# A change to a kernel

A Trainium2 kernel in raw Bass. Each change is traced through the code before it is run; then its result is given, and at the end why.

## The inputs

From the reference program:

~~~python
D_MODEL = 1024
BATCH = 1
SEQ = 512
DEPTH = 2
GLA_HEADS = 4
GLA_DK = 64
GLA_DV = 128
GLA_GATE_RANK = 16
GLA_GATE_TEMP = 16.0
GLA_CHUNK = 64
NSA_HEADS = 8
NSA_KV_GROUPS = 2
NSA_HPG = NSA_HEADS // NSA_KV_GROUPS
NSA_DH = 64
NSA_CMP_BLOCK = 32
NSA_CMP_STRIDE = 16
NSA_CMP_HIDDEN = 128
NSA_SEL_BLOCK = 64
NSA_TOPN = 16
NSA_WINDOW = 512
NSA_QBLOCK = 128
NSA_BRANCHES = 3
SGU_WIDTH = 2 * D_MODEL
SGU_GROUPS = 8
SGU_CHUNK = 128
FFN_HIDDEN = 4 * D_MODEL
NORM_EPS = 1e-6
NEG_BIG = -1e30
POS_BIG = 1e30
EVEN_PROJ_SIZES = (GLA_HEADS * GLA_DK, GLA_HEADS * GLA_DK, GLA_HEADS * GLA_DV, GLA_GATE_RANK, GLA_HEADS * GLA_DV, NSA_HEADS * NSA_DH, NSA_KV_GROUPS * NSA_DH, NSA_KV_GROUPS * NSA_DH, NSA_KV_GROUPS * NSA_DH, NSA_KV_GROUPS * NSA_DH, NSA_KV_GROUPS * NSA_DH, NSA_KV_GROUPS * NSA_DH, NSA_HEADS * NSA_BRANCHES)
EVEN_PROJ_WIDTH = sum(EVEN_PROJ_SIZES)
EVEN_MIX_WIDTH = GLA_HEADS * GLA_DV + NSA_HEADS * NSA_DH
DEPTH_2 = 1
HEAD_DIM = 64
N_HEADS_B = 4
def setup_inputs(seed=0):
    out = dict(first_inputs(seed))
    for name, value in second_inputs(seed + 1).items():
        if name != "x":
            out[name + "_2"] = value
    return out
def setup_inputs(seed=0):
    import zlib
    import numpy as np
    out = dict(_drawn_inputs(seed))
    spreads = {}
    factors = {'nsa_gate_b': 4.701,
     'o_ln_g': 3.8,
     'o_ln_b': 8.0,
     'b_ada_2': 6.216,
     'norm_mix_2': 8.0,
     'norm_ffn_2': 8.0,
     'norm_final_2': 2.781}
    for name, (base, spread) in spreads.items():
        noise = np.random.default_rng([zlib.crc32(name.encode()), seed]).standard_normal(out[name].shape)
        drawn = base * np.exp(spread * noise) if base else spread * noise
        out[name] = jnp.asarray(drawn.astype(out[name].dtype))
    for name, factor in factors.items():
        out[name] = (out[name] * factor).astype(out[name].dtype)
    return out
~~~

## The kernel

This version passes the check below. Parts that the changes do not touch are left out, as marked.

~~~python
from contextlib import ExitStack
import numpy as np
import concourse.bass as bass
from concourse import mybir
F32 = mybir.dt.float32
F32R = mybir.dt.float32r
I32 = mybir.dt.int32
ALU = mybir.AluOpType
ACT = mybir.ActivationFunctionType
AX = mybir.AxisListType
P = 128
SEQ, D = 512, 1024
NT = SEQ // P
DK = D // P
EPS = 1e-6
NEG = -1e30
TILE = 2048
HD = 64
GQ, GK, GV, GLR, GR, NQ, KC = 0, 256, 512, 1024, 1040, 1552, 2064
KS, VS, KW, VW, NG = 2320, 2448, 2576, 2704, 2832
GLA_HEADS, CH = 4, 64
RANK = 16
NG_COLS = 24
CMP_N, CMP_STRIDE, CMP_BLOCK = 31, 16, 32
FFN = 4096
SGU = 2048
# ... lines 27 to 33 left out
        self.engine, self.semaphore, self.n = engine, semaphore, 0
    def link(self, instruction):
        instruction.then_inc(self.semaphore, 1)
        self.n = self.n + 1
        self.engine.wait_ge(self.semaphore, self.n)
    def enter(self, it, links):
        self.base, self.links = self.n, links
# ... lines 41 to 45 left out
        self.first, self.count, self.unit, self.done, self.per = first, count, unit, done, per
E_IN = ("small", "gq", "gk", "gv0", "kc", "gv1", "nq0", "nq1", "ks_kw", "vs_vw", "gr0", "gr1")
def plan():
    order = [("e_in", len(E_IN), 2), ("e_out", 4, 0),
             ("f0_up0", 6, 2), ("f0_down0", 6, 0), ("f0_up1", 6, 2), ("f0_down1", 6, 0),
             ("f0_up2", 4, 2), ("f0_down2", 4, 0),
             ("o_u0", 2, 2), ("o_v", 8, 2), ("o_u", 6, 2), ("o_out", 8, 0),
             ("f1_up0", 6, 2), ("f1_down0", 6, 0), ("f1_up1", 6, 2), ("f1_down1", 6, 0),
             ("f1_up2", 4, 2), ("f1_down2", 4, 0),
# ... lines 55 to 58 left out
    for name, count, units in order:
# ... lines 60 to 64 left out
def program(nc, A, out):
    S, N_TILES, N_UNITS = plan()
    TWO_PIECES = tuple(E_IN.index(name) for name in ("small", "ks_kw", "vs_vw"))
    ctx = ExitStack()
    def loaded(n):
        return 16 * (n // 2 + 1) + 16 * sum(t <= n and t % 2 == n % 2 for t in TWO_PIECES)
# ... lines 71 to 81 left out
    with ctx:
# ... lines 83 to 86 left out
        w_raw = sb("w_raw", [P, 2, TILE])
        w_hi = sb("w_hi", [P, 2, TILE], F32R)
        w_lo = sb("w_lo", [P, 2, TILE], F32R)
        g1_row = sb("g1_row", [P, D])
        g2_row = sb("g2_row", [P, D])
        ident = sb("ident", [P, P])
# ... lines 93 to 103 left out
        branch_gate = sb("branch_gate", [P, NT, NG_COLS])
# ... lines 105 to 115 left out
        def place(name, shape, at_kb, dt=F32):
            stack = ExitStack()
            if at_kb:
                arena[0] += 1
                stack.enter_context(nc.sbuf_tensor(f"pad{arena[0]}", [P, int(at_kb * KB_)], F32))
            t = stack.enter_context(nc.sbuf_tensor(name, shape, dt))
            stack.close()
            return t
        W_, M_, R_, E_, X_, Y_ = 0, 4, 20, 24, 34, 66
# ... lines 125 to 127 left out
        row_gain = place("row_gain", [P, D], R_)
# ... lines 129 to 132 left out
        ada_w = place("ada_w", [P, 2, 1024], Y_ + 48)
        ada_acc = place("ada_acc", [P, 2, 1024], E_)
        e_t = place("e_t", [P, 8, SEQ], Y_)
        nq_t = place("nq_t", [P, 8, SEQ], Y_ + 16)
        k_sw = place("k_sw", [P, 2, SEQ], Y_ + 32)
# ... lines 138 to 144 stand in the diff
        cmp_one = place("cmp_one", [P, NT, 32], Y_ + 61.75)
        cmp_hid = place("cmp_hid", [P, 4, 32], Y_ + 62.25)
        k_cmp = place("k_cmp", [P, 2, 32], Y_ + 62.75)
        cmp_add = place("cmp_add", [P, NT, 32], Y_ + 63)
        cmp_x = place("cmp_x", [P, 2, 8, 2, CMP_N], W_)
        v_cmp = place("v_cmp", [P, NT, 2, HD], W_)
# ... lines 151 to 156 left out
        gn_square = place("gn_square", [P, 4, SEQ], M_ + 8)
        cmp_p = place("cmp_p", [P, 8, NT, 32], M_)
        cmp_pt = place("cmp_pt", [P, 8, P], M_ + 4)
        w_gate = place("w_gate", [P, 256], R_)
        gate_rows = place("gate_rows", [P, NG_COLS], R_ + 1)
# ... lines 162 to 170 stand in the diff
        gla_lo = place("gla_lo", [P, 4, SEQ], X_ + 16, F32R)
        u_t = place("u_t", [P, 8, SEQ], M_)
        v_ln = place("v_ln", [P, NT, SGU], Y_ + 32)
        y_hi = place("y_hi", [P, 16, SEQ], Y_, F32R)
        y_lo = place("y_lo", [P, NT, SGU], Y_ + 32, F32R)
# ... lines 176 to 202 left out
        ps = ctx.enter_context(nc.psum_tensor("ps", [P, 8, 512], F32))
        ps_flat = ps[:, :, :].rearrange("p b c -> p (b c)")
        def sem(name):
            return ctx.enter_context(nc.semaphore(name))
        w_loaded = [sem("w_loaded_even"), sem("w_loaded_odd")]
        w_hi_ready, w_lo_ready = sem("w_hi_ready"), sem("w_lo_ready")
        mm_done, bank_free = sem("mm_done"), sem("bank_free")
        acc_free, h2_ready = sem("acc_free"), sem("h2_ready")
# ... lines 211 to 215 left out
        squares, rstd_ready, xs_ready = sem("squares"), sem("rstd_ready"), sem("xs_ready")
        xt_done, x_hi_ready, x_ready = sem("xt_done"), sem("x_hi_ready"), sem("x_ready")
        m_added = sem("m_added")
        act_chain, dve_chain, pool_chain = sem("act_chain"), sem("dve_chain"), sem("pool_chain")
        consts_made, e_masks, s_masks = sem("consts_made"), sem("e_masks"), sem("s_masks")
        gates_added = sem("gates_added")
        cmp_mm, cmp_act = sem("cmp_mm"), sem("cmp_act")
        cmp_scored, cmp_less, cmp_exped, cmp_ready, cmp_turned, cmp_kept = (sem(x) for x in (
            "cmp_scored", "cmp_less", "cmp_exped", "cmp_ready", "cmp_turned", "cmp_kept"))
        gla_mm, gla_pre, gla_log, gla_exp, gla_ops = sem("gla_mm"), sem("gla_pre"), sem("gla_log"), sem("gla_exp"), sem("gla_ops")
        gla_a, gla_am, gla_ket, gla_ds, gla_s, gla_o, gla_oe = (sem(x) for x in (
            "gla_a", "gla_am", "gla_ket", "gla_ds", "gla_s", "gla_o", "gla_oe"))
        gn_sq, gn_mm, gn_ms, gn_rs, gn_spread, gn_done = (sem(x) for x in (
# ... lines 229 to 236 stand in the diff
        a_scored, a_maxed, a_exped, a_turned, a_copied, a_valued, a_normed, a_rowed, a_taken = (sem(x) for x in (
            "a_scored", "a_maxed", "a_exped", "a_turned", "a_copied", "a_valued", "a_normed", "a_rowed", "a_taken"))
        mg_ready, upa_gated = sem("mg_ready"), sem("upa_gated")
        far_turned, far_ready = sem("far_turned"), sem("far_ready")
        ada_loaded = [sem("ada_loaded0"), sem("ada_loaded1")]
        ada_sum, ada_mm, ada_mod, c_ready = sem("ada_sum"), sem("ada_mm"), sem("ada_mod"), sem("c_ready")
        h_ready, gate_used, y_value, y_hi_ready, cmp_loaded, cmp_x_ready, cmp_step = (sem(x) for x in (
            "h_ready", "gate_used", "y_value", "y_hi_ready", "cmp_loaded", "cmp_x_ready", "cmp_step"))
        final_done, stored = sem("final_done"), sem("stored")
        def rows(w):
            return w.rearrange("(k p) c -> p k c", p=P)
        w_e, w_eo = rows(A["e_w_in"][0]), rows(A["e_w_out"][0])
# ... lines 249 to 255 left out
        def by2(t, s):
            return t[:, s, :].rearrange("p (k c) -> p k c", k=2)
        PASSES = ["e_out", "f0_down0", "f0_down1", "f0_down2", "o_out", "f1_down0", "f1_down1",
                  "f1_down2", "s_out", "g_down0", "g_down1"]
        def h2_base(name):
            base = {"f0_0": 0, "f0_1": 12, "f0_2": 24, "f1_0": 32, "f1_1": 44, "f1_2": 56, "g_0": 64, "g_1": 76}
            return base[name]
# ... lines 263 to 268 left out
        HEADS = {1: "f0_up0", 2: "o_u0", 3: "f1_up0", 4: "s_qk", 5: "g_up0"}
        def x_base(p, a):
            return DK + 2 * DK * (p - 1) + DK * a
        def turned_piece(p, a, k):
# ... lines 273 to 280 stand in the diff
        DENSE_E = 2 * E_IN.index("gr0")
# ... lines 282 to 287 stand in the diff
            return [x for x, k in r_during(u) if k == DK - 1]
        S_UNITS = [(dil_, it, t, half) for dil_ in (True, False) for it in range(2) for t in range(NT) for half in range(2)]
        N_S = len(S_UNITS)
        class Filler:
            def __init__(self):
# ... lines 293 to 301 left out
                before, after = DK, (4, 4)
# ... lines 303 to 317 left out
            def unit(self, j):
# ... lines 319 to 329 left out
        def _(sp):
            def load(n, slot, pieces):
                if not isinstance(n, int) or n >= 2:
                    sp.wait_ge(w_lo_ready, n - 1)
                for dst, src in pieces:
                    sp.dma_start(dst, src).then_inc(w_loaded[slot], 16)
# ... lines 336 to 345 left out
            def load_rows(name, w, first_chunk):
                st = S[name]
                def body(i, q, it):
                    s = (st.first + q) % 2
                    load(i + st.first, s, [(by2(w_raw, s), w[:, bass.ds(i * 2 + first_chunk, 2), :])])
                tiles(sp, st, body)
# ... lines 352 to 361 left out
            def load_e(i):
# ... lines 363 to 372 left out
                else:
                    load(i, s, [(by8(w_raw, s), w_e[:, :, first[name]:first[name] + 256])])
            for i in range(4):
                load_e(i)
            for x in range(2):
                sp.dma_start(cmp_w1[x][:, :, :],
# ... lines 379 to 385 stand in the diff
            def mlp_loads(l, rows_before, h_before, src):
                load_rows(f"f{l}_down0", w_f2[l], 0)
                sp.wait_ge(h_ready, h_before)
# ... lines 389 to 426 left out
        def _(pool):
# ... lines 428 to 436 left out
            chain.link(nc.gpsimd.affine_select(out=ident[:, :], in_=ident[:, :], compare_op=ALU.not_equal, fill=1.0,
                                               base=0, pattern=[[-1, P]], channel_multiplier=1))
            chain.link(nc.gpsimd.affine_select(out=causal[:, :], in_=causal[:, :], compare_op=ALU.is_ge, fill=NEG,
                                               base=0, pattern=[[-1, P]], channel_multiplier=1))
# ... lines 441 to 451 left out
            for t in range(NT):
                pool.wait_ge(x_squares if t % 2 else squares, t // 2 + 1 if t % 2 else t + 2)
# ... lines 454 to 456 left out
            chain.link(nc.gpsimd.affine_select(out=gla_mask[:, :], in_=gla_mask[:, :], compare_op=ALU.is_ge, fill=0.0,
                                               base=0, pattern=[[1, P]], channel_multiplier=-1))
            chain.link(nc.gpsimd.affine_select(out=gla_mask[:, CH:P], in_=gla_mask[:, CH:P], compare_op=ALU.is_ge,
# ... lines 460 to 466 stand in the diff
                                    ALU.subtract).then_inc(w_lo_ready, 1)
            for t in range(NT):
                for tile_, fill in ((cmp_add, NEG), (cmp_one, 0.0)):
                    nc.gpsimd.affine_select(out=tile_[:, t, :], in_=tile_[:, t, :], compare_op=ALU.is_ge, fill=fill,
                                            base=P * t - (CMP_BLOCK - 1), pattern=[[-CMP_STRIDE, 32]],
# ... lines 472 to 474 left out
            nc.gpsimd.memset(v_cmp[:, :, :, :], 0.0).then_inc(e_masks, 1)
            for hd in range(GLA_HEADS):
                pool.wait_ge(bank_free, 4 + DENSE_E + hd + 1)
# ... lines 478 to 511 left out
            for g in range(8):
                last_ = nc.gpsimd.affine_select(out=w_s[:, g, :], in_=w_s[:, g, :], compare_op=ALU.is_ge,
                                                fill=0.0, base=0, pattern=[[-1, P]], channel_multiplier=1)
            last_.then_inc(s_masks, 1)
            for t in range(NT):
                pool.wait_ge(ln_stat, t + 1)
                chain.link(nc.gpsimd.tensor_scalar(mv[:, t, 1:2], mv[:, t, 1:2], EPS, None, ALU.add))
# ... lines 519 to 524 stand in the diff
            nc.gpsimd.iota(col_no[:, 0:256], pattern=[[1, 256]], base=0, channel_multiplier=0).then_inc(f_made, 1)
            nc.gpsimd.iota(col_no[:, 256:257], pattern=[[0, 1]], base=0, channel_multiplier=1).then_inc(f_made, 1)
            for f in range(DK):
                pool.wait_ge(bank_free, 4 + S["s_upb"].unit + f + 1)
# ... lines 529 to 533 left out
        def _(act):
            chain = Chain(act, act_chain)
            def split_hi(n, slot, arrived, used):
                act.wait_ge(w_loaded[slot], arrived)
                if not isinstance(used, int) or used > 0:
                    act.wait_ge(mm_done, used)
                nc.scalar.activation(w_hi[:, slot, :], w_raw[:, slot, :], ACT.Copy).then_inc(w_hi_ready, 1)
# ... lines 541 to 567 left out
            def bank_pair(t):
                return ps_flat[:, t * 1024:(t + 1) * 1024]
# ... lines 570 to 573 left out
            def turned_hi(p, a):
                for k in range(DK):
# ... lines 576 to 579 left out
                    if p >= 4 and k % 2:
                        nc.scalar.activation(dst, src, ACT.Identity, scale=gain,
                                             bias=col_bias[:, p - 4, k:k + 1]).then_inc(x_hi_ready, 1)
# ... lines 583 to 592 left out
            def post(pass_no, e, partial, h_before, p):
                n, st = S[HEADS[p]].first, S[PASSES[pass_no]]
                def sum_square(t):
                    if partial is None:
                        return
                    if partial:
                        act.wait_ge(m_added, m_adds[pass_no] + t + 1)
                        square_m(t, e + 2 * (t // 2) + t, m[:, t, :], bank_pair(t)).then_inc(squares, 1)
                    else:
                        act.wait_ge(mm_done, sum_done(pass_no, t))
                        square_m(t, e + 2 * (t // 2) + t, bank_pair(t), m[:, t, :]).then_inc(squares, 1)
                def h_square(t):
                    act.wait_ge(h_ready, h_before + t + 1)
                    square_m(t, e + (2 * (t // 2) + 2 if partial is not None else 0) + t, h[:, t, :], m[:, t, :]).then_inc(squares, 1)
                sum_square(0)
                sum_square(1)
# ... lines 609 to 616 stand in the diff
                h_square(3)
                turned_hi(p, 1)
            def copy_sum(pass_no):
                for t in range(NT):
                    act.wait_ge(mm_done, sum_done(pass_no, t))
                    nc.scalar.activation(m[:, t, :], bank_pair(t), ACT.Copy).then_inc(acc_free, 1)
            def cload(dst, src, s=consts_loaded):
                act.dma_start(dst, src, allow_slow_non_contiguous=True).then_inc(s, 16)
# ... lines 625 to 653 left out
            def take_in(x):
# ... lines 655 to 670 left out
                elif name == "kc":
                    for g in range(2):
                        lo = ps[g * HD:(g + 1) * HD, bank_, :]
                        nc.scalar.activation(x_c[0:HD, 2 * f + g, :], lo, ACT.Copy)
                        o = nc.scalar.activation(x_c[HD:P, 2 * f + g, 0:SEQ - 1], lo[:, 1:SEQ], ACT.Copy)
                elif name in ("nq0", "nq1"):
                    for z in range(2):
                        for half in range(2):
                            o = nc.scalar.activation(nq_t[half * HD:(half + 1) * HD, 4 * (name == "nq1") + 2 * f + z, :],
                                                     ps[z * HD:(z + 1) * HD, bank_, :], ACT.Copy, scale=HD ** -0.5)
                elif name == "ks_kw":
# ... lines 682 to 688 stand in the diff
                for b_ in range(2):
                    act.wait_ge(gla_mm, b_ + 1)
                    chain.link(nc.scalar.activation(cum[:, b_, :], ps[:, 6 + b_, :], ACT.Identity, bias=b_gate[:, b_:b_ + 1]))
                    chain.link(nc.scalar.activation(t1[:, b_, :], cum[:, b_, :], ACT.Abs))
                    chain.link(nc.scalar.activation(t1[:, b_, :], t1[:, b_, :], ACT.Exp, scale=-1.0))
                for b_ in range(2):
                    nc.scalar.activation(t1[:, b_, :], t1[:, b_, :], ACT.Ln, bias=1.0).then_inc(gla_pre, 1)
# ... lines 696 to 781 left out
            def n_stat(u):
                return att_stat[:, u % 2, :]
            def n_exp(u, z):
                it, t, half = N_UNITS_E[u]
                nk = P * (t + 1)
                act.wait_ge(n_maxed, 2 * u + z + 1)
# ... lines 788 to 823 stand in the diff
            def mlp_up(l, part):
                st, base = S[f"f{l}_up{part}"], h2_base(f"f{l}_{part}")
                def turn(i, q, it):
                    if part or i:
                        split_next(st, i, q, it)
                    for f in range(2):
                        unit_wait(st, i, f)
                        act.wait_ge(h2_ready, i * 2 + (base + f + 1))
# ... lines 832 to 1031 left out
        def _(dve):
            chain = Chain(dve, dve_chain)
            def split_lo(n, slot):
                dve.wait_ge(w_hi_ready, n + 1)
                nc.vector.tensor_tensor(w_lo[:, slot, :], w_raw[:, slot, :], w_hi[:, slot, :].bitcast(F32),
                                        ALU.subtract).then_inc(w_lo_ready, 1)
# ... lines 1038 to 1045 left out
            def bank_pair(t):
                return ps_flat[:, t * 1024:(t + 1) * 1024]
# ... lines 1048 to 1056 left out
            def turned_lo(p, a):
                for k in range(DK):
                    hi, dst = x_hi[:, k, 256 * a:256 * a + 256], x_lo[:, k, 256 * a:256 * a + 256]
# ... lines 1060 to 1071 left out
            def split_counted(n):
                dve.wait_ge(w_lo_ready, n)
                split_lo(n, n % 2)
            def splits_halved(name):
                st = S[name]
                for i in range(st.count - 1):
                    split_next(st, i, i)
# ... lines 1079 to 1107 stand in the diff
                turned_lo(p, 1)
            def add_sum(pass_no, t):
                dve.wait_ge(mm_done, sum_done(pass_no, t))
                nc.vector.tensor_tensor(m[:, t, :], m[:, t, :], bank_pair(t), ALU.add).then_inc(m_added, 1)
            nc.vector.memset(small[:, 16:17], 0.0).then_inc(h2_ready, 2)
            nc.vector.memset(small[:, 17:18], 0.0).then_inc(gate_used, 2)
            for t in (1, 3):
                dve.wait_ge(x_loaded[t], 16)
                nc.vector.tensor_tensor_reduce(out=m[:, t, :], in0=h[:, t, :], in1=h[:, t, :], scale=1.0 / D, scalar=0.0,
                                               op0=ALU.mult, op1=ALU.add, accum_out=ss[:, t:t + 1]).then_inc(x_squares, 1)
# ... lines 1118 to 1248 left out
            def n_stat(u):
                return att_stat[:, u % 2, :]
            def n_max(u, z):
                it, t, half = N_UNITS_E[u]
                nk = P * (t + 1)
                scores = ps[:, 2 * (u % 2) + z, 0:nk]
                dve.wait_ge(n_scored, 2 * u + z + 1)
# ... lines 1256 to 1278 stand in the diff
                hd = x - DENSE_E
                if hd == 0:
                    dve.wait_ge(bank_free, 4 + DENSE_E)
# ... lines 1282 to 1315 stand in the diff
            def two_parts(hi, lo, src):
                chain.link(nc.vector.tensor_copy(hi, src))
                return nc.vector.tensor_tensor(lo, src, hi.bitcast(F32), ALU.subtract)
            def mlp_up(l, part):
                st = S[f"f{l}_up{part}"]
# ... lines 1321 to 1597 left out
        def _(pe):
# ... lines 1599 to 1661 left out
            def straight_tile(st, i, q):
# ... lines 1663 to 1665 left out
                for t in range(NT):
# ... lines 1667 to 1669 left out
                    for k in range(DK):
                        toks = slice(t * P, (t + 1) * P)
# ... lines 1672 to 1690 left out
            def tail(name, part, p):
# ... lines 1692 to 1695 left out
                part(c - 1, 0).then_inc(mm_done, 1)
                part(c - 1, 1).then_inc(mm_done, 1)
                part(c - 2, 2)
                part(c - 2, 3).then_inc(mm_done, 1)
                part(c - 1, 2).then_inc(mm_done, 1)
                if p is not None:
# ... lines 1702 to 1708 stand in the diff
                    if ready is not None:
                        pe.wait_ge(ready, i * 2 + (base + 2))
                    s, toks = (st.first + i) % 2, slice(t * P, (t + 1) * P)
                    hi, lo = by2(w_hi, s), by2(w_lo, s)
                    for half in range(2):
                        for kk in range(2):
                            k, cols = i * 2 + kk, slice(half * 512, half * 512 + 512)
                            lo_part = a_lo[:, t, k * P:(k + 1) * P] if by_token else a_lo[:, k, toks]
                            o = mm3(ps[:, 2 * t + half, :], a_hi[:, k, toks], lo_part, hi[:, kk, cols], lo[:, kk, cols],
# ... lines 1718 to 1734 stand in the diff
            pe.wait_ge(consts_loaded, 16 * 10)
            for which, count in ((0, 120), (1, 54)):
                nc.tensor.transpose(ps[:, which, 0:count], const_rows[0:count, which, :],
                                    ident[0:count, 0:count]).then_inc(consts_turned, 1)
            pe.wait_ge(consts_taken, 2)
            first_transposes()
            def dense(x, middle):
                i, f = e_unit(x)
                name, s, bank_ = E_IN[i], i % 2, x % 3
                if f == 0 and x < 2:
                    pe.wait_ge(w_hi_ready, i + 1)
# ... lines 1746 to 1748 left out
                hi, lo = by8(w_hi, s), by8(w_lo, s)
# ... lines 1750 to 1754 left out
                elif name in ("gv0", "gv1", "vs_vw"):
                    for t in (2 * f, 2 * f + 1):
                        for k in range(DK):
                            toks = slice(t * P, (t + 1) * P)
# ... lines 1759 to 1917 left out
            def n_scores(u):
                it, t, half = N_UNITS_E[u]
                hd, g, nk, toks = 2 * it + half, it // 2, P * (t + 1), slice(t * P, (t + 1) * P)
                if u >= 2:
                    pe.wait_ge(n_exped, 2 * u - 2)
                elif u:
                    pe.wait_ge(gn_done, 1)
                for z in range(2):
                    r = slice(z * HD, (z + 1) * HD)
                    nc.tensor.matmul(ps[:, 2 * (u % 2) + z, 0:nk], nq_t[r, hd, toks], k_sw[r, g, 0:nk],
# ... lines 1928 to 1960 stand in the diff
                    pe.wait_ge(w_lo_ready, i + 1)
                    pe.wait_ge(cmp_kept, 2)
                    pe.wait_ge(bank_free, 4 + x)
                hi, lo, blk = by8(w_hi, i % 2), by8(w_lo, i % 2), slice(f * P, (f + 1) * P)
                o = mm3(ps[:, 7, :], hi[:, k, blk], lo[:, k, blk], x_hi[:, k, :], x_lo[:, k, :], k == 0, k == DK - 1)
                if k == DK - 1:
                    o.then_inc(mm_done, 1)
# ... lines 1968 to 1971 left out
            for k in range(4, DK):
                fill_r(DENSE_E, k)
            def e_part(i, t):
                st = S["e_out"]
# ... lines 1976 to 2009 stand in the diff
            tail("e_out", e_part, 1)
            def ada(cc):
# ... lines 2012 to 2021 left out
            def mlp_layer(l, first_pass, frees):
                chunks = {(0, 1): {1: 0, 4: 1}, (0, 2): {1: 2, 3: 3}, (1, 1): {2: 4}, (1, 2): {1: 5}}
                for part in range(3):
# ... lines 2025 to 2035 left out
                                pe.wait_ge(ada_mod, taken_at[i])
                            ada(taken_at[i])
# ... lines 2038 to 2044 stand in the diff
            def mixed(f):
                if f == 0:
                    pe.wait_ge(ln_done, 4)
                    pe.wait_ge(ws_copied, 4)
                if f >= 4:
                    pe.wait_ge(mix_evac, f - 3)
# ... lines 2051 to 2071 left out
                        nc.tensor.matmul(ps[:, 6 + half, :], ones[:, :],
                                         w_st[:, 4 * half:4 * half + 4, :].rearrange("p g t -> p (g t)"),
                                         start=True, stop=True).then_inc(ws_mm, 1)
# ... lines 2075 to 2083 stand in the diff
                turned_tile(S["s_qk"], i)
            straight("s_va", 1)
            def far_unit(x):
                st, (i, f) = S["s_va"], divmod(x + 2, 2)
                s = (st.first + i) % 2
                if f == 0:
                    pe.wait_ge(w_lo_ready, st.first + i + 1)
                pe.wait_ge(bank_free, st.unit + 2 * i + f + 1)
                hi, lo, blk = by8(w_hi, s), by8(w_lo, s), slice(f * P, (f + 1) * P)
# ... lines 2093 to 2108 left out
            def s_scores(u):
                s = u % 2
                dil_, it, t, half = S_UNITS[u]
                r, toks = slice(half * HD, (half + 1) * HD), slice(t * P, (t + 1) * P)
# ... lines 2113 to 2224 left out
            for name, first in (("s_upb", 2),):
                st = S[name]
                s = st.first % 2
                pe.wait_ge(w_lo_ready, st.first + 1)
                hi, lo = by2(w_hi, s), by2(w_lo, s)
                for f in range(DK):
                    pe.wait_ge(bank_free, st.unit + f + 1)
                    cols = slice(f * P, (f + 1) * P)
                    for k in range(2):
# ... lines 2234 to 2250 stand in the diff
        'w_ada_2', 'b_ada_2', 'norm_mix_2', 'w_in_2', 'b_forget_2', 'w_up_a_2', 'w_up_b_2', 'w_out_2', 'norm_ffn_2',
        'w_ffn_in_2', 'w_ffn_out_2', 'norm_final_2']
def kernel(**inputs):
# ... lines 2254 to 2264 left out
~~~

## The check

Each version is built for the chip and then run in the instruction-level simulator with its race detector on. The run must end, and the outputs must be finite and agree with the reference within bounds. A version can fail by a data race, a semaphore race, a deadlock, NaN or inf, wrong values, a read of memory that it has not written, or a refusal by the build. The simulator fills memory that was never written with NaN and refuses most reads of bytes that still belong to an earlier tile. The race detector takes semaphore waits and drains, with what follows from them, as order. Queue order serves between TensorE's matmuls and transposes, except in the row-tile case below; on another engine it does not order a compute instruction's write after an earlier compute instruction's read, whatever the distance. It also counts as data races, when nothing orders them, two engines on one PSUM bank and 32-partition quadrant, reads included; two matmuls from different row tiles of one tiling mode into one bank and quadrant; and two Pool instructions in which different Q7 cores both read or both write the same 16 partitions, the cores being counted from each operand's start partition. A wait on an engine's compute instruction covers its earlier compute instructions. Most reads of SBUF or PSUM bytes last written under another tensor's name are refused, padding included.

## Change 1, to the kernel above

~~~diff
--- before.py
+++ after.py
@@ -138,7 +138,7 @@
         x_c = place("x_c", [P, 4, SEQ], Y_ + 36)
         o_gla = place("o_gla", [P, 4, SEQ], Y_ + 36)
         g_v = place("g_v", [P, NT, 512], Y_ + 44)
-        v_sw = place("v_sw", [P, NT, 4, HD + 1], Y_ + 52)
+        v_sw = place("v_sw", [P, NT, 4, HD], Y_ + 52)
         k_end = place("k_end", [P, 2, SEQ], Y_ + 56.25)
         k_end_t = place("k_end_t", [P, 2, P], Y_ + 60.25)
         gla_mask = place("gla_mask", [P, P], Y_ + 61.25)
@@ -162,9 +162,9 @@
         cmp_w2 = place("cmp_w2", [P, 2, HD], R_ + 1.5)
         keep = place("keep", [P, SEQ], R_ + 2)
         n_causal = place("n_causal", [P, SEQ], R_ + 2)
-        n_rows = place("n_rows", [P, 2, P], R_)
         n_prob = place("n_prob", [P, 2, 2, SEQ], E_)
-        n_prob_t = place("n_prob_t", [P, 2, 2, SEQ], M_ + 8)
+        n_prob_t = [place("n_prob_t0", [P, 2, SEQ], M_ + 8), place("n_prob_t1", [P, 2, SEQ], M_ + 12),
+                    place("n_prob_t2", [P, 2, SEQ], Y_ + 56.25)]
         nsa_hi = place("nsa_hi", [P, 4, SEQ], Y_, F32R)
         nsa_lo = place("nsa_lo", [P, 4, SEQ], Y_ + 44, F32R)
         gla_hi = place("gla_hi", [P, 4, SEQ], X_, F32R)
@@ -229,8 +229,8 @@
             "gn_sq", "gn_mm", "gn_ms", "gn_rs", "gn_spread", "gn_done"))
         cmp_multiplied, cmp_copied = sem("cmp_multiplied"), sem("cmp_copied")
         r_tanh, gla_value, gla_hi_ready, gla_ready = (sem(x) for x in ("r_tanh", "gla_value", "gla_hi_ready", "gla_ready"))
-        n_scored, n_maxed, n_exped, n_turned, n_copied, n_valued, n_normed, n_rowed, n_taken = (sem(x) for x in (
-            "n_scored", "n_maxed", "n_exped", "n_turned", "n_copied", "n_valued", "n_normed", "n_rowed", "n_taken"))
+        n_scored, n_maxed, n_exped, n_scaled, n_turned, n_copied, n_valued, n_taken = (sem(x) for x in (
+            "n_scored", "n_maxed", "n_exped", "n_scaled", "n_turned", "n_copied", "n_valued", "n_taken"))
         ln_stat, ln_rstd, ln_done = sem("ln_stat"), sem("ln_rstd"), sem("ln_done")
         ws_mm, ws_copied, mix_mm, mix_evac, y_ready = (sem(x) for x in ("ws_mm", "ws_copied", "mix_mm", "mix_evac", "y_ready"))
         f_made, f_sum, up_ready = sem("f_made"), sem("f_sum"), sem("up_ready")
@@ -273,8 +273,8 @@
             bank_ = 4 * a + (S[HEADS[p]].unit + (0, 1, 0, 1, 2, 3, 2, 3)[k]) % 4
             c = (0, 0, 1, 1, 0, 0, 1, 1)[k] * 256
             return ps[:, bank_, c:c + 256]
-        mixed_after = {4: (0, 1), 5: (2,), 6: (3, 4), 7: (5,), 8: (6,), 9: (7, 8), 10: (9,), 11: (10,), 12: (11, 12),
-                       13: (13,), 14: (14,), 15: (15,)}
+        mixed_after = {6: (0, 1), 7: (2, 3), 8: (4,), 9: (5, 6), 10: (7, 8), 11: (9,), 12: (10, 11), 13: (12, 13),
+                       14: (14,), 15: (15,)}
         m_adds = {2: 0, 3: 4, 6: 8, 7: 12, 10: 16}
         N_UNITS_E = [(it, t, half) for it in range(4) for t in (3, 1, 2, 0) for half in range(2)]
         N_N = len(N_UNITS_E)
@@ -282,6 +282,9 @@
         def e_unit(x):
             return {1: (1, 0), 2: (0, 1)}.get(x, divmod(x, 2))
         r_first = {DENSE_E + 1: 2, DENSE_E + 2: 12, DENSE_E + 3: 22}
+        E_OUT = (2, 0, 1, 3)
+        hi_parts = {2: (11, 0), 3: (11, 1), 11: (12, 0), 12: (12, 1)}
+        lo_parts = {4: (11, 0), 5: (11, 1), 13: (12, 0), 14: (12, 1)}
         def r_during(u):
             return [(x, u - at) for x, at in r_first.items() if at <= u < at + DK]
         def r_finished(u):
@@ -379,7 +382,9 @@
                              A["nsa_cmp_w1"][0, x].rearrange("(a q) h -> q a h", q=P)).then_inc(cmp_loaded, 16)
             for i in range(4, len(E_IN)):
                 load_e(i)
-            load_rows("e_out", w_eo, 0)
+            for i, chunk in enumerate(E_OUT):
+                n = S["e_out"].first + i
+                load(n, n % 2, [(by2(w_raw, n % 2), w_eo[:, 2 * chunk:2 * chunk + 2, :])])
             sp.wait_ge(n_taken, N_N // 2)
             row(A["norm_g"][0, 1])
             load_cols("f0_up0", w_f1[0], 0)
@@ -460,7 +465,6 @@
                                                fill=0.0, base=-CH, pattern=[[0, CH]], channel_multiplier=1))
             nc.gpsimd.memset(am[:, :, :, :], 0.0)
             nc.gpsimd.memset(cmp_hid[:, :, :], 0.0)
-            nc.gpsimd.memset(v_sw[:, :, :, HD:HD + 1], 1.0)
             nc.gpsimd.memset(small[:, 21:22], 4.0 * EPS)
             pool.wait_ge(w_hi_ready, 1)
             nc.gpsimd.tensor_tensor(w_lo[:, 0, :], w_raw[:, 0, :], w_hi[:, 0, :].bitcast(F32),
@@ -519,6 +523,7 @@
                 nc.gpsimd.tensor_tensor(mv[:, t, 1:2], mv[:, t, 1:2], neg_half[:, 0:1],
                                         ALU.pow).then_inc(ln_rstd, 1)
             rstds_halved(4, 3)
+            pool.wait_ge(h2_ready, 2 + h2_base("f1_0") + 6)
             ada_chunk(4)
             ada_chunk(5)
             rstds_halved(4, 4)
@@ -609,8 +614,11 @@
                 h_square(0)
                 h_square(1)
                 split_hi(n, n % 2, loaded(n), st.done + st.count + 1)
-                sum_square(2)
+                if not partial:
+                    sum_square(2)
                 turned_hi(p, 0)
+                if partial:
+                    sum_square(2)
                 sum_square(3)
                 split_hi(n + 1, (n + 1) % 2, loaded(n + 1), st.done + st.count + 3)
                 h_square(2)
@@ -682,7 +690,7 @@
                     for g in range(2):
                         o = nc.scalar.activation(k_sw[f * HD:(f + 1) * HD, g, :], ps[g * HD:(g + 1) * HD, bank_, :], ACT.Copy)
                 else:
-                    o = nc.scalar.activation(v_sw[:, 2 * f:2 * f + 2, :, 0:HD], src.rearrange("p (t x d) -> p t x d", t=2, x=4),
+                    o = nc.scalar.activation(v_sw[:, 2 * f:2 * f + 2, :, :], src.rearrange("p (t x d) -> p t x d", t=2, x=4),
                                              ACT.Copy)
                 o.then_inc(bank_free, 1)
             def gate_logs():
@@ -788,36 +796,47 @@
                 if u >= 2:
                     act.wait_ge(n_turned, 2 * (u - 2) + z + 1)
                 nc.scalar.activation(n_prob[:, u % 2, z, 0:nk], ps[:, 2 * (u % 2) + z, 0:nk], ACT.Exp, scale=-1.0,
-                                     bias=n_stat(u)[:, z:z + 1]).then_inc(n_exped, 1)
+                                     bias=n_stat(u)[:, z:z + 1], accum_out=n_stat(u)[:, 2 + z:3 + z]).then_inc(n_exped, 1)
             def n_copy(u, z):
                 it, t, half = N_UNITS_E[u]
                 nk = P * (t + 1)
                 act.wait_ge(n_turned, 2 * u + z + 1)
-                if u >= 2:
-                    act.wait_ge(n_valued, u - 1)
-                nc.scalar.activation(n_prob_t[:, u % 2, z, 0:nk], ps[:, 4, 0:nk], ACT.Copy).then_inc(n_copied, 1)
+                if u >= 3:
+                    act.wait_ge(n_valued, 2 * ((u - 3) // 2) + z + 1)
+                nc.scalar.activation(n_prob_t[u % 3][:, z, 0:nk], ps[:, 4 + 2 * z, 0:nk], ACT.Copy).then_inc(n_copied, 1)
             def take_r(x):
                 act.wait_ge(mm_done, x + 1)
                 nc.scalar.activation(e_t[:, 4 + x - DENSE_E, :], ps[:, 7, :], ACT.Tanh, scale=0.5).then_inc(r_tanh, 1)
-                if x % 2 and x > DENSE_E:
-                    n = (x + 1) // 2 + 1
-                    split_hi(n, n % 2, loaded(n), x + 1)
-            n_exp(0, 0)
-            n_exp(0, 1)
-            n = DENSE_E // 2 + 1
-            split_hi(n, n % 2, loaded(n), DENSE_E)
+            def gla_high(hd):
+                act.wait_ge(gla_value, hd + 1)
+                nc.scalar.activation(gla_hi[:, hd, :], o_gla[:, hd, :], ACT.Copy).then_inc(gla_hi_ready, 1)
+            def split_hi_part(n, part):
+                if part == 0:
+                    act.wait_ge(w_loaded[n % 2], loaded(n))
+                    act.wait_ge(mm_done, 2 * (n - 1))
+                c = slice(part * TILE // 2, (part + 1) * TILE // 2)
+                o = nc.scalar.activation(w_hi[:, n % 2, c], w_raw[:, n % 2, c], ACT.Copy)
+                if part:
+                    o.then_inc(w_hi_ready, 1)
+            for u in range(2):
+                n_exp(u, 0)
+                n_exp(u, 1)
             take_r(DENSE_E)
             for u in range(N_N):
-                for z in range(2):
-                    n_copy(u, z)
-                    if u + 1 < N_N:
-                        n_exp(u + 1, z)
+                n_copy(u, 0)
+                n_copy(u, 1)
+                if u + 2 < N_N:
+                    n_exp(u + 2, 0)
+                    n_exp(u + 2, 1)
                 if u:
                     for x in r_finished(u - 1):
                         take_r(x)
-                for hd in {N_N - 3: (0, 1), N_N - 2: (2, 3)}.get(u, ()):
-                    act.wait_ge(gla_value, hd + 1)
-                    nc.scalar.activation(gla_hi[:, hd, :], o_gla[:, hd, :], ACT.Copy).then_inc(gla_hi_ready, 1)
+                if u in hi_parts:
+                    split_hi_part(*hi_parts[u])
+            n = len(E_IN) + 1
+            split_hi(n, n % 2, loaded(n), 2 * len(E_IN))
+            for hd in range(GLA_HEADS):
+                gla_high(hd)
             for i in range(1, 3):
                 split_next(S["e_out"], i, i % 2, i // 2)
             post(0, 4, False, 0, 1)
@@ -1079,29 +1098,33 @@
             def post(pass_no, e, partial, row_no, p):
                 n = S[HEADS[p]].first
                 dve.wait_ge(rows_loaded, 16 * row_no)
+                def gained(t):
+                    dve.wait_ge(squares, e + 2 * (t // 2) + t + 1)
+                    chain.link(nc.vector.tensor_tensor(m[:, t, :], m[:, t, :] if partial else bank_pair(t),
+                                                       row_gain[:, :], ALU.mult))
                 def joined(t):
                     q = e + 2 * (t // 2) + t
-                    dve.wait_ge(squares, q + 1)
-                    chain.link(nc.vector.tensor_tensor(m[:, t, :], m[:, t, :] if partial else bank_pair(t),
-                                                       row_gain[:, :], ALU.mult))
                     dve.wait_ge(rstd_ready, q + 1)
                     nc.vector.scalar_tensor_tensor(h[:, t, :], m[:, t, :], rstd[:, q % 16:q % 16 + 1], h[:, t, :],
                                                    ALU.mult, ALU.add).then_inc(h_ready, 1)
-                if partial:
-                    add_sum(pass_no, 0)
-                    add_sum(pass_no, 1)
+                for t in (0, 1):
+                    if partial:
+                        add_sum(pass_no, t)
+                    if t == 0:
+                        gained(0)
                 joined(0)
+                gained(1)
                 joined(1)
                 normed(0, e + 2)
                 normed(1, e + 3)
                 split_counted(n)
-                if partial:
-                    add_sum(pass_no, 2)
                 turned_lo(p, 0)
-                if partial:
-                    add_sum(pass_no, 3)
-                joined(2)
-                joined(3)
+                for t in (2, 3):
+                    if partial:
+                        add_sum(pass_no, t)
+                for t in (2, 3):
+                    gained(t)
+                    joined(t)
                 normed(2, e + 6)
                 split_counted(n + 1)
                 normed(3, e + 7)
@@ -1256,23 +1279,20 @@
                 nc.vector.tensor_tensor_reduce(
                     out=scores, in0=scores, in1=n_causal[:, SEQ - nk:SEQ], scale=-1.0, scalar=3.0e38,
                     op0=ALU.add, op1=ALU.min, accum_out=n_stat(u)[:, z:z + 1]).then_inc(n_maxed, 1)
-            def n_norm(u):
+            def n_scale(u):
                 it, t, half = N_UNITS_E[u]
-                pair, hd, st_ = u // 2, 2 * it + half, n_stat(u)
-                dst = n_rows[:, pair % 2, half * HD:(half + 1) * HD]
-                dve.wait_ge(n_valued, u + 1)
-                chain.link(nc.vector.reciprocal(st_[:, 2:4], ps[:, 5 + half, HD:HD + P + 1:P]))
-                chain.link(nc.vector.tensor_tensor(st_[:, 2:4], st_[:, 2:4], branch_gate[:, t, 3 * hd + 1:3 * hd + 3], ALU.mult))
-                if pair >= 2:
-                    dve.wait_ge(n_rowed, pair - 1)
-                chain.link(nc.vector.tensor_scalar(dst, ps[:, 5 + half, 0:HD], st_[:, 2:3], None, ALU.mult))
-                chain.link(nc.vector.scalar_tensor_tensor(dst, ps[:, 5 + half, P:P + HD], st_[:, 3:4], dst, ALU.mult, ALU.add))
-                nc.vector.tensor_tensor(dst, dst, ps[:, 5 + half, 2 * P:2 * P + HD], ALU.add).then_inc(n_normed, 1)
+                hd, nk, st_ = 2 * it + half, P * (t + 1), n_stat(u)
+                dve.wait_ge(n_exped, 2 * u + 2)
+                chain.link(nc.vector.reciprocal(st_[:, 4:6], st_[:, 2:4]))
+                for z in range(2):
+                    part = n_prob[:, u % 2, z, 0:nk]
+                    nc.vector.tensor_scalar(part, part, st_[:, 4 + z:5 + z], branch_gate[:, t, 3 * hd + 1 + z:3 * hd + 2 + z],
+                                            ALU.mult, ALU.mult).then_inc(n_scaled, 1)
             def n_take(pair):
                 it, t, half = N_UNITS_E[2 * pair]
                 toks = slice(t * P, (t + 1) * P)
-                src, hi, lo = ps[:, 6, 3 * P:4 * P], nsa_hi[:, it, toks], nsa_lo[:, it, toks]
-                dve.wait_ge(n_rowed, pair + 1)
+                src, hi, lo = ps[:, 5, 0:P], nsa_hi[:, it, toks], nsa_lo[:, it, toks]
+                dve.wait_ge(n_valued, 2 * pair + 2)
                 chain.link(nc.vector.tensor_copy(hi, src))
                 nc.vector.tensor_tensor(lo, src, hi.bitcast(F32), ALU.subtract).then_inc(n_taken, 1)
             def gate_r(x):
@@ -1282,34 +1302,39 @@
                 dve.wait_ge(r_tanh, hd + 1)
                 nc.vector.scalar_tensor_tensor(e_t[:, 4 + hd, :], e_t[:, 4 + hd, :], 1.0, ps[:, 7, :],
                                                ALU.add, ALU.mult).then_inc(bank_free, 1)
-                if x % 2 and x > DENSE_E:
-                    split_lo((x + 1) // 2 + 1, ((x + 1) // 2 + 1) % 2)
             def gla_part(hd):
                 dve.wait_ge(gla_hi_ready, hd + 1)
                 nc.vector.tensor_tensor(gla_lo[:, hd, :], o_gla[:, hd, :], gla_hi[:, hd, :].bitcast(F32),
                                         ALU.subtract).then_inc(gla_ready, 1)
-            n_max(0, 0)
-            n_max(0, 1)
-            n_max(1, 0)
-            n_max(1, 1)
-            split_lo(DENSE_E // 2 + 1, (DENSE_E // 2 + 1) % 2)
+            def split_lo_part(n, part):
+                dve.wait_ge(w_hi_ready, n + 1)
+                c = slice(part * TILE // 2, (part + 1) * TILE // 2)
+                o = nc.vector.tensor_tensor(w_lo[:, n % 2, c], w_raw[:, n % 2, c], w_hi[:, n % 2, c].bitcast(F32), ALU.subtract)
+                if part:
+                    o.then_inc(w_lo_ready, 1)
+            for u in range(2):
+                n_max(u, 0)
+                n_max(u, 1)
+            n_scale(0)
             gate_r(DENSE_E)
             for u in range(N_N):
-                if u >= 2:
-                    n_norm(u - 2)
+                if u % 2 == 0 and u >= 4:
+                    n_take((u - 4) // 2)
                 if u + 2 < N_N:
                     n_max(u + 2, 0)
                     n_max(u + 2, 1)
-                if u % 2 and u >= 3:
-                    n_take((u - 3) // 2)
+                if u + 1 < N_N:
+                    n_scale(u + 1)
                 if u:
                     for x in r_finished(u - 1):
                         gate_r(x)
-                for hd in {N_N - 2: (0, 1), N_N - 1: (2, 3)}.get(u, ()):
-                    gla_part(hd)
-            n_norm(N_N - 2)
-            n_norm(N_N - 1)
+                if u in lo_parts:
+                    split_lo_part(*lo_parts[u])
+            n_take(N_N // 2 - 2)
             n_take(N_N // 2 - 1)
+            split_lo(len(E_IN) + 1, (len(E_IN) + 1) % 2)
+            for hd in range(GLA_HEADS):
+                gla_part(hd)
             for i in range(1, 3):
                 split_next(S["e_out"], i, i % 2)
             post(0, 4, False, 1, 1)
@@ -1702,7 +1727,7 @@
                     transposed(p, 0)
                     transposed(p, 1)
                 part(c - 1, 3).then_inc(mm_done, 1)
-            def summed(name, pass_no, a_hi, a_lo, ready=None, base=0, by_token=False, before=None):
+            def summed(name, pass_no, a_hi, a_lo, ready=None, base=0, by_token=False, before=None, order=(2, 3, 0, 1)):
                 st = S[name]
                 def part(i, t):
                     pe.wait_ge(w_lo_ready, st.first + i + 1)
@@ -1718,17 +1743,20 @@
                                     i == 0 and kk == 0, i == st.count - 1 and kk == 1)
                     return o
                 halved = name in HALVED
-                for i in range(st.count - 2 * halved):
+                for t in order:
+                    if t == 0:
+                        pe.wait_ge(bank_free, 4 + st.unit)
+                    if t == 2 and by_token:
+                        pe.wait_ge(mix_evac, 16)
+                    o = part(0, t)
+                o.then_inc(mm_done, 1)
+                for i in range(1, st.count - 2 * halved):
                     for t in range(NT):
                         o = part(i, t)
                         if t == NT - 1 or i == st.count - 1:
                             o.then_inc(mm_done, 1)
                 if halved:
                     tail(name, part, before)
-            def all_units(name):
-                st = S[name]
-                per = 2
-                pe.wait_ge(bank_free, 4 + st.unit + st.count * per)
             pe.wait_ge(consts_made, 1)
             for _ in range(32):
                 nc.tensor.matmul(ps[:, 7, 0:P], ones[:, :], ident[:, :], start=True, stop=True)
@@ -1928,33 +1956,30 @@
                                      start=True, stop=True).then_inc(n_scored, 1)
             def n_turn(u, z):
                 it, t, half = N_UNITS_E[u]
-                if u == 0 and z == 0:
-                    pe.wait_ge(gn_done, 2)
-                pe.wait_ge(n_exped, 2 * u + z + 1)
-                if u or z:
-                    pe.wait_ge(n_copied, 2 * u + z)
+                pe.wait_ge(n_scaled, 2 * u + z + 1)
+                if u:
+                    pe.wait_ge(n_copied, 2 * (u - 1) + z + 1)
+                else:
+                    pe.wait_ge(gn_done, 2 + 2 * z)
                 for i in range(t + 1):
-                    o = nc.tensor.transpose(ps[:, 4, i * P:(i + 1) * P], n_prob[:, u % 2, z, i * P:(i + 1) * P], ident[:, :])
+                    o = nc.tensor.transpose(ps[:, 4 + 2 * z, i * P:(i + 1) * P], n_prob[:, u % 2, z, i * P:(i + 1) * P], ident[:, :])
                 o.then_inc(n_turned, 1)
-            def n_values(u):
-                it, t, half = N_UNITS_E[u]
-                hd, g = 2 * it + half, it // 2
-                pe.wait_ge(n_copied, 2 * u + 2)
-                if u >= 2:
-                    pe.wait_ge(n_normed, u - 1)
-                else:
-                    pe.wait_ge(gn_done, 3 + u)
-                if half and u >= 2:
-                    pe.wait_ge(n_taken, u // 2)
-                for z in range(2):
-                    for i in range(t + 1):
-                        nc.tensor.matmul(ps[:, 5 + half, z * P:z * P + HD + 1], n_prob_t[:, u % 2, z, i * P:(i + 1) * P],
-                                         v_sw[:, i, 2 * z + g, :], start=(i == 0), stop=(i == t))
-                nc.tensor.matmul(ps[:, 5 + half, 2 * P:2 * P + HD], cmp_pt[:, hd, :], v_cmp[:, t, g, :],
-                                 start=True, stop=True).then_inc(n_valued, 1)
-            def n_rows_turn(pair):
-                pe.wait_ge(n_normed, 2 * pair + 2)
-                nc.tensor.transpose(ps[:, 6, 3 * P:4 * P], n_rows[:, pair % 2, :], ident[:, :]).then_inc(n_rowed, 1)
+            def n_values(part):
+                pair, z = divmod(part, 2)
+                it, t, half = N_UNITS_E[2 * pair]
+                g = it // 2
+                pe.wait_ge(n_copied, 2 * (2 * pair + 1) + z + 1)
+                if z == 0 and pair:
+                    pe.wait_ge(n_taken, pair)
+                for i in range(t + 1):
+                    for half in range(2):
+                        o = nc.tensor.matmul(ps[half * HD:(half + 1) * HD, 5, 0:P], v_sw[:, i, 2 * z + g, :],
+                                             n_prob_t[(2 * pair + half) % 3][:, z, i * P:(i + 1) * P],
+                                             start=(z == 0 and i == 0), stop=False)
+                for half in range(2 * z):
+                    o = nc.tensor.matmul(ps[half * HD:(half + 1) * HD, 5, 0:P], v_cmp[:, t, g, :], cmp_pt[:, 2 * it + half, :],
+                                         start=False, stop=True)
+                o.then_inc(n_valued, 1)
             def fill_r(x, k):
                 i, f = divmod(x, 2)
                 if k == 0:
@@ -1976,34 +2001,32 @@
                 pe.wait_ge(w_lo_ready, st.first + i + 1)
                 s, toks = (st.first + i) % 2, slice(t * P, (t + 1) * P)
                 hi, lo = by2(w_hi, s), by2(w_lo, s)
-                src_hi, src_lo = (gla_hi, gla_lo) if i < 2 else (nsa_hi, nsa_lo)
+                src_hi, src_lo = (gla_hi, gla_lo) if E_OUT[i] < 2 else (nsa_hi, nsa_lo)
                 for half in range(2):
                     for kk in range(2):
-                        k, cols_ = (2 * i + kk) % 4, slice(half * 512, half * 512 + 512)
+                        k, cols_ = (2 * E_OUT[i] + kk) % 4, slice(half * 512, half * 512 + 512)
                         o = mm3(ps[:, 2 * t + half, :], src_hi[:, k, toks], src_lo[:, k, toks], hi[:, kk, cols_], lo[:, kk, cols_],
                                 i == 0 and kk == 0, i == 3 and kk == 1)
                 return o
             for u in range(N_N):
-                n_turn(u, 0)
                 if u + 2 < N_N:
                     n_scores(u + 2)
+                n_turn(u, 0)
                 n_turn(u, 1)
-                if u % 2 and u >= 3:
-                    n_rows_turn((u - 3) // 2)
+                if u >= 2:
+                    n_values(u - 2)
                 for x, k in r_during(u):
                     fill_r(x, k)
-                if u:
-                    n_values(u - 1)
-            pe.wait_ge(w_lo_ready, S["e_out"].first + 1)
-            pe.wait_ge(gla_ready, 4)
+            n_values(N_N - 2)
+            n_values(N_N - 1)
+            pe.wait_ge(n_taken, N_N // 4)
             e_part(0, 0)
-            n_values(N_N - 1)
             e_part(0, 1)
-            n_rows_turn(N_N // 2 - 1)
             pe.wait_ge(n_taken, N_N // 2)
             pe.wait_ge(bank_free, 4 + 2 * len(E_IN))
             e_part(0, 2)
             e_part(0, 3).then_inc(mm_done, 1)
+            pe.wait_ge(gla_ready, 4)
             for t in range(NT):
                 o = e_part(1, t)
             o.then_inc(mm_done, 1)
@@ -2038,7 +2061,6 @@
                     for cc in taken_at.values():
                         pe.wait_ge(ada_mod, cc + 1)
                     pe.wait_ge(acc_free, frees + 4 * part)
-                    all_units(f"f{l}_up{part}")
                     summed(f"f{l}_down{part}", first_pass + part, h2_hi, h2_lo, h2_ready, 2 + h2_base(f"f{l}_{part}"),
                            before=2 + 2 * l)
             mlp_layer(0, 1, 0)
@@ -2075,9 +2097,7 @@
             st = S["o_u"]
             for i in range(st.count):
                 turned_tile(st, i, None, None, after_unit)
-            pe.wait_ge(bank_free, 4 + st.unit + 2 * st.count)
-            pe.wait_ge(mix_evac, 16)
-            summed("o_out", 4, y_hi, y_lo, y_ready, 0, True, 3)
+            summed("o_out", 4, y_hi, y_lo, y_ready, 0, True, 3, (1, 0, 2, 3))
             mlp_layer(1, 5, 8)
             head(4)
             for i in range(2, S["s_qk"].count):
@@ -2234,17 +2254,14 @@
                         o = mm3(ps[:, (st.unit + f) % 4, :], hi[:, k, cols], lo[:, k, cols],
                                 yt_hi[:, first + k, :], yt_lo[:, first + k, :], k == 0, k == 1)
                     o.then_inc(mm_done, 1)
-            pe.wait_ge(bank_free, 4 + S["s_upb"].unit + DK)
             summed("s_out", 8, mg_hi, mg_lo, mg_ready, 0, before=5)
             head(5)
             for i in range(2, S["g_up0"].count):
                 turned_tile(S["g_up0"], i)
-            all_units("g_up0")
             summed("g_down0", 9, h2_hi, h2_lo, h2_ready, 2 + h2_base("g_0"))
             pe.wait_ge(acc_free, 18)
             turned("g_up1")
             pe.wait_ge(acc_free, 20)
-            all_units("g_up1")
             summed("g_down1", 10, h2_hi, h2_lo, h2_ready, 2 + h2_base("g_1"))
 _INS = ['x', 'norm_g', 'ffn_w1', 'ffn_w2', 'e_w_in', 'e_w_out', 'gla_w_gate', 'gla_b_gate', 'gla_norm', 'nsa_gate_b',
         'nsa_cmp_pos', 'nsa_cmp_w1', 'nsa_cmp_w2', 'o_w_in', 'o_ln_g', 'o_ln_b', 'o_w_s', 'o_b_s', 'o_w_out', 'c_2',
~~~

### Trace

1. The hunks, in order.
- `v_sw` loses its ones column, and its memset goes. `n_rows` goes. `n_prob_t` becomes three 4 KiB tiles, the third at `Y_ + 56.25`.
- Semaphores: `n_scaled` is added; `n_normed` and `n_rowed` go.
- `mixed_after` is rescheduled. `E_OUT`, `hi_parts` and `lo_parts` are new. The `e_out` loads are permuted.
- Pool waits on `h2_ready` before `ada_chunk(4)`.
- ACT `post` moves `sum_square(2)`.
- The NSA loops on ACT, DVE and PE are rebuilt: `accum_out`, `n_scale`, turns in banks 4 and 6, values in bank 5.
- DVE `post` separates `gained` from `joined`.
- `summed` gets `order` and takes over the bank waits. `all_units` and the explicit waits before `o_out` and `s_out` go.

2. Space and names. `v_sw` is 4·4·64·4 = 4096 bytes, `Y_+52` to `Y_+56`. `n_prob_t2` covers `Y_+56.25` to `60.25`, exactly `k_end`. Its first write is `n_copy(2, 0)`, which waits on `n_turned`, behind PE's GLA work in queue order. Tiles 0 and 1 cover the former `n_prob_t` bytes with the same mapping for u = 0 and 1. ACT writes each part before PE reads it. No ones column is read any more. `n_stat` now needs columns 0 to 5; the width of `att_stat` is left out.

3. Can `n_stat` or `n_prob` be overwritten early? `n_exp(2, z)` waits on `n_turned` for unit 0. Those turns waited on `n_scaled`, so unit 0's scaling has read the sums. The reciprocal for unit 2 waits `n_exped` 6, which follows the same turns. In a middle trip, `n_exp(12)` stands behind the turns of 10. `n_scale` waits `2 * u + 2`, so both sums exist. These accesses are ordered.

4. The triple buffer. `n_copy(3, 0)` overwrites tile 0 after `n_valued` 1, part 0, issued by PE at u=2. `n_copy(5, 1)` waits for 2·1+1+1 = 4, part 3, which reads units 2 and 3. `n_copy(31, 1)` waits for 2·14+2 = 30, part 29. Each wait names the part that reads the old bytes, and that part precedes the needed turn or depends only on earlier copies. No cycle appears.

5. Bank 5. Part 0 starts at partitions 0-63 and 64-127. The Trainium skill's PSUM page puts `first_mm` clearing at bank × written quadrants, so the second half's start leaves the first half's bits alone. z=1 adds with no start, and the compressed matmul ends each half with `stop=True`. For pair 1, z=0 waits `n_taken` 1. DVE's `n_take(0)` at u=4 waits `n_valued` 2, reached at PE u=3. The last takes, 14 and 15, follow the loop. Bank 5 is ordered, and the transposed operands give 64×128 outputs.

6. Turns use banks 4 and 6 after `gn_done` 2 and 4, and each later one waits for the same bank's previous copy. Bank 7 stays with `fill_r`. No two engines meet there.

7. Weight splits. Tile 11's hi parts wait `mm_done` 20, after tile 9; its lo parts at DVE u=4 and 5 raise `w_lo_ready` to 12 before `fill_r(22, 0)` at u=12. Tile 12 waits `mm_done` 22, finished at u=9. Tile 13 waits 24, finished at u=29. Each increment comes once. `gla_high` writes `X_` only after that 24, so the `x_hi` readers are finished.

8. `e_out`. Chunk 2 pairs with NSA rows k=0,1, chunks 0 and 1 with GLA, and chunk 3 with NSA k=2,3. `n_taken` 8 covers `it` 0 and 1. Banks 0-3 are free because the copies PE awaited stand behind the last exponentials. Banks 4-7 wait for `n_taken` 16 and `bank_free` 28. This matches.

9. `post`. In the partial case ACT runs `turned_hi(p, 0)` before `sum_square(2)`, while DVE runs `turned_lo(p, 0)` before `add_sum(2)`. The count order on `squares` stays e, e+1, then the two h squares, then e+4 and e+5. `gained(t)` waits for the matching count before rewriting `m`, and its link orders the later `joined`. No wait cycle.

10. `mixed_after` lists 0 to 15 once each. If `u_t` is reused every eight units, unit 8's slot holds f=0, taken after unit 6, and unit 15's holds f=7, taken after unit 10. The consumers' lines are left out, but the printed schedule has no inversion. Pool's new wait is 2+32+6 = 40 on `h2_ready`, reached within `f1_up0`, before chunk 4's use in part 1.

11. Moved bank waits in `summed`. Default order is (2, 3, 0, 1). Parts 2 and 3 write banks 4-7; then `if t == 0: pe.wait_ge(bank_free, 4 + st.unit)` stands before parts 0 and 1, banks 0-3. For `f0_down0`, up units occupy banks 0-3 and the wait precedes both writes. The default closes.

12. `o_out` passes `(1, 0, 2, 3)`. Is t=1 covered? The first trip matches neither `if`, so `part(0, 1)` is issued at once, writing `ps[:, 2 * t + half, :]`, banks 2 and 3. Units before `o_u`: 24+32+4+16 = 76; its 12 units are 76 to 87. With the `unit % 4` rotation seen in `turned_piece` and `s_upb`, units 86 and 87 lie in banks 2 and 3. The removed line waited `bank_free` 4+76+12 = 92, covering both evacuations. The same 92 now comes only before t=0, after bank 2 and 3 matmuls are queued.

13. Does another wait cover them? `part` waits `w_lo_ready` for the first `o_out` tile, a weight split whose slot depends on matmuls of `o_u` tile 4, and `y_ready` 2, the first two y pieces. `mixed(15)` waits `mix_evac` 12, the evacuation of f=11, scheduled after unit 12. `mix_evac` 16 is awaited only at t=2. None requires the evacuation of unit 87. The body of `turned_tile` is left out, but a wait before its matmul cannot cover reading that matmul's own result.

14. Consequence. PE may write bank 3 while another engine still reads unit 87 there, on all quadrants. PE's queue orders its own writes only. The PSUM page requires engines to be kept apart by bank × quadrant.

15. Weighing. The NSA rebuild and the split schedule close on their counts. The `o_out` order leaves banks 2 and 3 written ahead of the wait that protects them. The forecast is a reported data race between `part(0, 1)` and the evacuation of the last `o_u` units.

Verdict before the run: it fails with a data race (chance of passing: 12 in 100).

### Result

The version failed with a data race.

~~~text
PsumBankConflict: PSUM bank conflict (core 0): PE WRITE(ps) and the earlier Activation READ(ps) both use PSUM bank 2, partitions 0-31, and nothing orders them: the earlier instruction is Activation instruction #453 and engine PE is only synchronized with Activation instructions through #452.
Prior Instruction I-2522 : ACT Activation wait:S[y_value]>=7 out=[dt.float32@u_t_set+3072:[[4096, 128], [1, 512]]] in=[dt.float32@ps_set+1024:[[4096, 128], [1, 512]], 0, 1, 0] func=ActivationFunctionType.Gelu_apprx_tanh  update:S[bank_free]++1
Current Instruction I-11386 :  PE Matmult wait:S[y_ready]>=2 out=[dt.float32@ps_set+1024:[[4096, 128], [1, 512]]] in=[dt.float32r@w_hi_set:[[4096, 128], [1, 512]], dt.float32r@y_hi_set+128:[[8192, 128], [1, 128]]] start_tensor_calc=True stop_tensor_calc=False tile_size=(128, 128) tile_position=(0, 0) 
~~~

## Trying a fix

Step 12 found it. The order `(1, 0, 2, 3)` sends `part(0, 1)` ahead of `bank_free` 92; ps_set+1024 is bank 2, where Activation #453 still reads unit 86, with PE ordered through #452. Putting t=0 first supplies that wait before all four banks.

~~~diff
--- before.py
+++ after.py
@@ -2098,5 +2098,5 @@
             for i in range(st.count):
                 turned_tile(st, i, None, None, after_unit)
-            summed("o_out", 4, y_hi, y_lo, y_ready, 0, True, 3, (1, 0, 2, 3))
+            summed("o_out", 4, y_hi, y_lo, y_ready, 0, True, 3, (0, 1, 2, 3))
             mlp_layer(1, 5, 8)
             head(4)
~~~

`bank_free` 92 now stands before banks 0 to 3, and `mix_evac` 16 still stands before banks 4 to 7. The removed code awaited both counts earlier, so no new cycle can arise, and the first trip still raises `mm_done` once. The default order already reaches t=0 before t=1. The remaining risk is a later fault hidden by this one, most likely around `s_out`, where banks 4 to 7 are written first. Chance of passing: 88 in 100.

The patched version passed the check.

The passing run confirms that t=0 first closes the fault and that the check finds no second one; the patched version was not run on a chip. It cures the fault: the count 92 now precedes banks 0 to 3. It gives up the t=1-first order, and t=0 still waits, as in the failing version, for units 86 and 87, whose banks it does not write. The later `mix_evac` wait is kept. No other printed caller passes its own `order`.

## Why change 1 failed

Two engines on one PSUM bank and quadrant must be ordered by a wait, reads included; the check and the Trainium skill's PSUM page both say so. Before the change, the explicit `bank_free` wait ahead of `summed` stood before every part. The page says an overlap on trn2 raises `PSUM_COLLISION` and mostly gives colliding readers wrong data, so a chip would be harmed when the two overlap (not run).

The trace in hindsight. Step 12 decided it, with 13 ruling out other cover; both hold. Step 14 illustrates with bank 3 and unit 87, while the message reports bank 2 and, by the likely rotation, unit 86, which step 12 also names. The result settles step 13's doubt whether `w_lo_ready`, `y_ready` or `mix_evac` cover the read of bank 2. Bank 3 is likely the same but was not reported. Step 12's bank rotation, step 10's eight-slot `u_t` reuse and step 13's weight slot rest on left-out lines; slot 6 and bank 2 in the message fit the first two. Step 11 closes the default order on one example, `f0_down0`; the patched version passed with that order left as it was.

To carry over. When a bank wait moves from before a loop to one iteration inside it, walk every caller's iteration order and check that each bank's first write comes after a wait covering the last access to it by another engine.
